# A change to a kernel

A Trainium2 kernel in raw Bass. Each change is traced through the code before it is run; then its result is given, and at the end why.

## The inputs

From the reference program:

~~~python
D_MODEL = 1024
BATCH = 1
SEQ = 256
DEPTH = 1
SSD_INNER = D_MODEL
SSD_HEAD_DIM = 64
SSD_HEADS = SSD_INNER // SSD_HEAD_DIM
SSD_GROUPS = 4
SSD_STATE = 128
SSD_CHUNK = 128
SSD_CONV = 4
SSD_BC = SSD_GROUPS * SSD_STATE
SSD_CONV_CH = SSD_INNER + 2 * SSD_BC
DT_MIN = 0.001
DT_MAX = 0.1
ATT_HEAD_DIM = 64
ATT_HEADS = D_MODEL // 128
ATT_INNER = ATT_HEADS * ATT_HEAD_DIM
Q_BLOCK = 128
N_GROUPS = 4
EXPERTS_PER_GROUP = 4
N_EXPERTS = N_GROUPS * EXPERTS_PER_GROUP
TOP_K = 2
EXPERT_FF = D_MODEL // 2
IN_SIZES = (SSD_INNER, SSD_CONV_CH, SSD_HEADS, ATT_INNER, ATT_INNER, ATT_INNER, ATT_HEADS, D_MODEL, D_MODEL)
N_IN = sum(IN_SIZES)
N_MOD = 6
DEEPNORM_ALPHA = (2 * DEPTH) ** 0.25
DEEPNORM_BETA = (8 * DEPTH) ** -0.25
LN_EPS = 1e-5
DEPTH_2 = 2
HEAD_DIM = 64
ROPE_THETA = 10000.0
NORM_EPS = 1e-6
QUERY_BLOCK = 128
N_MEM = 256
SWA_HEADS = 8
SWA_KV_HEADS = 2
SWA_WINDOW = 128
NSA_HEADS = 8
NSA_KV_GROUPS = 2
NSA_CMP_BLOCK = 32
NSA_CMP_STRIDE = 16
NSA_SEL_BLOCK = 64
def setup_inputs(seed=0):
    out = dict(first_inputs(seed))
    for name, value in second_inputs(seed + 1).items():
        if name != "x":
            out[name + "_2"] = value
    return out
def setup_inputs(seed=0):
    import zlib
    import numpy as np
    out = dict(_drawn_inputs(seed))
    spreads = {}
    factors = {'b_mod': 3.553,
     'conv_b': 5.441,
     'd_skip': 3.688,
     'ssd_norm_w': 4.55,
     'b_router_group': 6.046,
     'b_router_expert': 8.0,
     'swa_sinks_2': 3.651,
     'nsa_pe_k_2': 8.0,
     'mla_q_norm_2': 3.851,
     'norm_xattn_2': 3.464}
    for name, (base, spread) in spreads.items():
        noise = np.random.default_rng([zlib.crc32(name.encode()), seed]).standard_normal(out[name].shape)
        drawn = base * np.exp(spread * noise) if base else spread * noise
        out[name] = jnp.asarray(drawn.astype(out[name].dtype))
    for name, factor in factors.items():
        out[name] = (out[name] * factor).astype(out[name].dtype)
    return out
~~~

## The kernel

This version passes the check below. Parts that the changes do not touch are left out, as marked.

~~~python
from contextlib import ExitStack
import numpy as np
import concourse.bass as bass
from concourse import mybir
F32 = mybir.dt.float32
F32R = mybir.dt.float32r
I32 = mybir.dt.int32
ALU = mybir.AluOpType
ACT = mybir.ActivationFunctionType
AX_X = mybir.AxisListType.X
P = 128
SEQ = 256
TB = SEQ // P
D = 1024
KD = D // P
HALF = 512
LN_EPS = 1e-5
RMS_EPS = 1e-6
MASKED = 1e30
SSD_HEADS, SSD_P, SSD_GROUPS, SSD_N = 16, 64, 4, 128
# ... lines 21 to 28 left out
FF = D // 2
KF = FF // P
# ... lines 31 to 36 left out
HEADS, HD = 8, 64
# ... lines 38 to 49 left out
SLOTS = 3
SLOT = KD * HALF
# ... lines 52 to 54 left out
    def __init__(self, ap, full, free, given=0):
        self.ap, self.full, self.free, self.given = ap, full, free, given
# ... lines 57 to 59 left out
    def turn(self, name, rnd=0):
# ... lines 61 to 68 left out
    def nth(self, part, name, rnd=0):
        return self.start[part] + rnd * self.per[part] + self.uses[part].index(name) + 1
class Steps:
    def __init__(self, eng, sem):
        self.eng, self.sem, self.base, self.n, self.rnd, self.per = eng, sem, 0, 0, 0, 0
    def begin(self, rnd, per):
        self.n, self.rnd, self.per = 0, rnd, per
    def done(self, ins):
        ins.then_inc(self.sem, 1)
        self.n += 1
# ... lines 79 to 83 left out
        self.n, self.rnd, self.per = 0, 0, 0
class Named:
    def __init__(self, sem, **parts):
        self.sem, self.parts, self.start, total = sem, {}, {}, 0
# ... lines 88 to 91 left out
    def at(self, part, name, rnd=0):
# ... lines 93 to 97 left out
FIRST_CHUNKS = (MOD_FIRST + ["dtf"] + [f"xbc{i}" for i in range(4)] + ["q", "k", "v", "z0", "z1", "ga0", "ga1", "mod8", "gs0", "mod9", "att", "gs1",
# ... lines 99 to 101 left out
LAYER_CHUNKS = ([f"in{i}" for i in IN_ORDER] + ["g0", "qb", "kvb", "g1", "g2", "cmp", "g3", "g4", "g5"]
                + ["bra", "brb", "brc", "memk", "out0", "out1", "memv", "xq", "xo"]
                + [f"gu{i}" for i in range(KFF // 2)] + [f"fd{i}" for i in range(6)])
FOX_STEPS = [("fox", pp, qb) for pp in range(2) for qb in range(TB)]
SWA_STEPS = [("swa", pp, qb) for pp in range(2) for qb in range(TB)]
CMP_STEPS = [("cmp", 0, qb) for qb in range(TB)]
SEL_STEPS = [("sel", pp, qb) for pp in range(2) for qb in range(TB)]
WIN_STEPS = [("win", pp, qb) for pp in range(2) for qb in range(TB)]
# ... lines 110 to 116 stand in the diff
def chunk_size(name):
    if name.startswith("in"):
        return KD * (IN_AT[int(name[2:]) + 1] - IN_AT[int(name[2:])])
    return (KFF % KF) * D if name == "fd5" else SLOT
def step_tag(step):
    return f"{step[0]}{step[1]}{step[2]}"
def keys_of(step):
# ... lines 124 to 132 left out
def place_chunks():
    place, at, landed = {}, 0, [0] * SLOTS
    for part, (rounds, names) in PARTS.items():
        per = [0] * SLOTS
        for j, name in enumerate(names):
            per[(at + j) % SLOTS] += 16 * PIECES.get(name, 1) * (name != "unused")
        seen = [0] * SLOTS
        for j, name in enumerate(names):
            s = (at + j) % SLOTS
            seen[s] += 16 * PIECES.get(name, 1) * (name != "unused")
            place[part, name] = (s, landed[s] + seen[s], per[s])
        landed = [a + rounds * b for a, b in zip(landed, per)]
# ... lines 145 to 151 stand in the diff
        def sb(name, shape, dt=F32):
            return ctx.enter_context(nc.sbuf_tensor(name, shape, dt))
        def sem(name):
            return ctx.enter_context(nc.semaphore(name))
        ring_at = -(-nc.sbuf_base // 32) * 32
        ring = sb("ring", [P, SLOTS, SLOT])
# ... lines 158 to 240 left out
        hid_t = view(at + 4 * D, KF, P)
# ... lines 242 to 266 left out
        fox_o, fox_ot = view(at, TB, HALF), view(at + 1024, KF, SEQ)
# ... lines 268 to 279 left out
        gate_t = view(at, TB, 3 * D)
# ... lines 281 to 289 left out
        qt = view(at, 8, SEQ)
        merged = view(at, TB, D)
        at += 2048
        kt = view(at, 8, SEQ)
        kc_t = arena[:, at + 512:at + 512 + 4 * 272].rearrange("p (v g n) -> p v g n", v=2, g=2)
        at += 2048
        o_a, o_b, o_c = (view(at + 1024 * i, TB, HALF) for i in range(3))
        lat_t = view(at + 1024, 5, SEQ)
        at += 3072
        o_t = view(at, KF, SEQ)
# ... lines 300 to 316 left out
        kv_rows = h_rows
        mem_rows = h_rows
        mem_t = view(S_AT, KD, SEQ)
        assert at <= ARENA, at
        QT_AT, LAT_AT = TB * PW + TB * 3 * D + 2816, TB * PW + TB * 3 * D + 2816 + 8192
# ... lines 322 to 325 left out
        high_w = {name: (early_places if name.startswith("in") else late_places)[i % 2] for i, name in enumerate(SPLIT)}
        first_places = view_r("first_w0", S_AT - 2048, SLOT), view_r("first_w1", 0, SLOT)
        high_w.update({name: first_places[i % 2] for i, name in enumerate(FIRST_SPLIT)})
        first_high = view_r("first_high", 6 * D + CONV_TILES * SEQ, KD, SEQ)
        mix_high, mix_low = view_r("mix_high", LAT_AT, KD, SEQ), view_r("mix_low", LAT_AT + KD * SEQ, KD, SEQ)
        ROT_AT, KT_AT = QT_AT - 2816, QT_AT + 2048
        o_low = {"a": view_r("oa_low", LAT_AT - 1024, KF, SEQ), "b": view_r("ob_low", SLOT, KF, SEQ), "c": view_r("oc_low", ROT_AT, KF, SEQ)}
        o_high = {"a": view_r("oa_high", ROT_AT + 1024, KF, SEQ), "b": view_r("ob_high", KT_AT, KF, SEQ), "c": view_r("oc_high", KT_AT + 1024, KF, SEQ)}
        o_low["x"], o_high["x"] = o_low["a"], o_high["a"]
        mg_high, mem_high, hf_high = (view_r(name, v, KD, SEQ) for name, v in (("mg_high", ROT_AT), ("mem_high", KT_AT + 3072), ("hf_high", QT_AT)))
        hx_high, mem_low, h_low = mem_high, view_r("mem_low", S_AT, KD, SEQ), h_t_r
        ff_high, ff_low = view_r("ff_high", KT_AT, KFF, SEQ), view_r("ff_low", TB * PW, KFF, SEQ)
        def bank(name, first, n):
            ap = ctx.enter_context(nc.psum_tensor(f"ps_{name}", [P, n * HALF], F32))
            return Bank(ap, sem(f"{name}_full"), sem(f"{name}_free"))
        G0, G1 = bank("g0", 0, 1), bank("g1", 1, 1)
# ... lines 342 to 348 stand in the diff
                return (S, PT)[MOD_SUMMED.index(i) % 2]
            return G[i // 2 if i < len(MOD_FIRST) else i % 2]
        def mod_cols(i):
            return mod[:, i // 2, i % 2 * HALF:(i % 2 + 1) * HALF]
        def banks_of(part, tag):
            return (S, PT) if part == "layer" and tag in ASIDE else G
        M0, M1, MO, MX = (Bank(b.ap, sem(f"expert_{n}_full"), sem(f"expert_{n}_free"), given)
                          for n, b, given in (("g0", G0, 2), ("g1", G1, 2), ("o", O, 1), ("x", X, 1)))
# ... lines 357 to 382 left out
        norms = ["mix", "qn", "kvn", "mem", "xattn", "ffn"]
        x_ready = Named(sem("x_ready"), mid=(1, ["x"]), layer=(LAYERS, ["ffn"]))
        squares = Named(sem("squares"), first=(1, ["gy"]), layer=(LAYERS, norms), last=(1, ["out"]))
        var_ready = Named(sem("var_ready"), first=(1, ["h", "gy", "ln1", "h2"]), mid=(1, ["ln2"]), layer=(LAYERS, norms), last=(1, ["out"]))
        rstd_ready = Named(sem("rstd_ready"), first=(1, ["h", "gy", "ln1", "h2"]), mid=(1, ["ln2"]), layer=(LAYERS, norms), last=(1, ["out"]))
        gy_ready = sem("gy_ready")
        rows = Named(sem("rows_ready"), first=(1, ["h_left", "h_right", "gy", "mg", "h2"]),
                     layer=(LAYERS, ["mix", "swa", "nsa", "twice", "lat", "mk", "blk", "hcv", "ob", "mem", "merged", "xattn", "ffn"]))
        masked = Named(sem("scores_masked"), first=(1, [step_tag(s) for s in FOX_STEPS]), layer=(LAYERS, [step_tag(s) for s in LAYER_STEPS]))
        probs = Named(sem("probs_ready"), first=(1, [step_tag(s) for s in FOX_STEPS]), layer=(LAYERS, [step_tag(s) for s in LAYER_STEPS]))
# ... lines 393 to 400 left out
        def chunk(eng, part, name, rnd=0):
# ... lines 402 to 408 left out
        def _(pe):
# ... lines 410 to 413 left out
            def begin(part):
                per = LAYER_USES if part == "layer" else {}
# ... lines 416 to 424 left out
            def turn_rows(tag, pieces, rnd=0, size=P, ready={}):
                for r in range(0, len(pieces), 2):
                    if r // 2 in ready:
                        pe.wait_ge(*ready[r // 2])
                    b = (X, O)[r // 2 % 2]
                    claim(b, f"{tag}{r // 2}", rnd)
                    for i, piece in enumerate(pieces[r:r + 2]):
                        for tb in range(TB):
                            ins = pe.transpose(b.ap[0:size, i * SEQ + tb * P:i * SEQ + (tb + 1) * P], piece(tb), ident[:, :])
                    ins.then_inc(b.full, 1)
            def weights(part, name, k, n, rnd=0):
                if name in (SPLIT if part == "layer" else FIRST_SPLIT):
                    return split_chunk(name, k, n, rnd, part)
                return keys(chunk(pe, part, name, rnd), k, n)
# ... lines 439 to 443 left out
            def product_rows(part, name, tag, lhs, w, nk, lo, n, rnd=0, last=True, blocks=range(TB)):
                for tb in blocks:
                    b = banks_of(part, tag)[tb]
                    claim(b, tag, rnd)
                    both = passes(lhs, w)
                    for k in range(nk):
                        for i, (x, a) in enumerate(both):
                            ins = pe.matmul(b.ap[:, 0:n], x[:, k, tb * P:(tb + 1) * P], a[:, k, lo:lo + n],
                                            start=k == 0 and i == 0, stop=k == nk - 1 and i == len(both) - 1)
                    ins.then_inc(b.full, 1)
                if last:
                    used[part, name] = (b, tag)
            def product_turned(part, name, tag, rhs, w, nk, rnd=0):
                for f in range(4):
                    b = G[f // 2]
                    if f % 2 == 0:
                        claim(b, tag, rnd)
                    for k in range(nk):
                        both = passes(w, rhs)
                        for i, (a, x) in enumerate(both):
# ... lines 464 to 467 left out
                used[part, name] = (G1, tag)
            def product_wide(part, name, lhs, rnd=0):
                w = weights(part, name, KF, D, rnd)
# ... lines 471 to 512 left out
            def attention(part, steps, q, kk, v, rnd=0, width=HD, filler=None):
                for step in steps[:2]:
                    score_step(part, step, q, kk(step), rnd)
                for n, step in enumerate(steps):
                    if filler and step in FILLERS:
                        filler(FILLERS[step])
                    turn_probs(part, step, rnd)
                    if n + 2 < len(steps):
                        score_step(part, steps[n + 2], q, kk(steps[n + 2]), rnd)
                    output_step(part, step, v, rnd, width)
# ... lines 523 to 554 left out
            turn_rows("h", [lambda tb, k=k: h_rows[:, tb, k * P:(k + 1) * P] for k in range(KD)],
                      ready={0: (rows.sem, rows.at("first", "h_left")), 2: (rows.sem, rows.at("first", "h_right"))})
# ... lines 557 to 574 left out
            pe.wait_ge(O.free, O.nth("first", step_tag(FOX_STEPS[-1])))
# ... lines 576 to 634 left out
            pe.wait_ge(rows.sem, rows.at("first", "gy"))
# ... lines 636 to 641 left out
            pe.wait_ge(rows.sem, rows.at("first", "mg"))
# ... lines 643 to 649 left out
            pe.wait_ge(rows.sem, rows.at("first", "h2"))
# ... lines 651 to 697 left out
            with pe.Fori(0, n_pairs) as q:
# ... lines 699 to 705 left out
                for e in range(2):
                    lanes = slice(e * SLOT_TOKENS, (e + 1) * SLOT_TOKENS)
                    for kind, b in enumerate((M0, M1)):
# ... lines 709 to 718 left out
                for k in range(KF):
# ... lines 720 to 728 left out
                for e in range(2):
                    wd = keys(pair_weights(4 + e), KF, D)
                    lanes = slice(e * SLOT_TOKENS, (e + 1) * SLOT_TOKENS)
                    for half, y in enumerate((MO, MX)):
                        if e == 0:
                            claim(y, "out", q)
                        for k in range(KF):
                            ins = pe.matmul(y.ap[lanes, :], hid_t[:, k, lanes], wd[:, k, half * HALF:(half + 1) * HALF],
                                            start=k == 0, stop=k == KF - 1)
# ... lines 738 to 747 left out
            with pe.Fori(0, LAYERS) as l:
# ... lines 749 to 751 left out
                pe.wait_ge(rows.sem, rows.at("layer", "mix", l))
                turn_rows("mix", [lambda tb, k=k: h_rows[:, tb, k * P:(k + 1) * P] for k in range(KD)], l)
                turned("layer", "mix", 4, l)
                for i in IN_ORDER:
                    n = IN_AT[i + 1] - IN_AT[i]
                    product_rows("layer", f"in{i}", f"in{i}", (mix_high, mix_low), split_chunk(f"in{i}", KD, n, l), KD, 0, n, l)
                def gate_product(name):
                    product_rows("layer", name, name, h_t, keys(chunk(pe, "layer", name, l), KD, HALF), KD, 0, HALF, l)
                gate_product("g0")
                pe.wait_ge(rows.sem, rows.at("layer", "lat", l))
                turn_rows("lat", [lambda tb, k=k: lat[:, tb, k * P:(k + 1) * P] for k in range(5)], l)
# ... lines 763 to 765 left out
                product_rows("layer", "qb", "qb0", lat_t, w, 3, 0, HALF, l, last=False)
                product_rows("layer", "qb", "qb1", lat_t, w, 3, HALF, n - HALF, l)
                w = keys(chunk(pe, "layer", "kvb", l), 2, D)
                product_rows("layer", "kvb", "kvb0", lat_t[:, 3:5, :], w, 2, 0, HALF, l, last=False)
                product_rows("layer", "kvb", "kvb1", lat_t[:, 3:5, :], w, 2, HALF, HALF, l)
                def pair(src, lo, i):
                    return lambda tb: src[:, tb, lo + i * P:lo + (i + 1) * P]
                pe.wait_ge(rows.sem, rows.at("layer", "twice", l))
                turn_rows("nsc", [pair(kc_twice, 0, i) for i in range(4)], l)
                pe.wait_ge(rows.sem, rows.at("layer", "swa", l))
                turn_rows("swa", [pair(swa_r, 0, i) for i in range(4)] + [lambda tb: swa_r[:, tb, 512:640]], l)
                turned("layer", "swa", 3, l)
                attention("layer", SWA_STEPS, qt, lambda s: kt, lambda s, i, b: proj[:, b, C_AV + HD * (i // 2):C_AV + HD * (i // 2 + 1)], l,
                          filler=gate_product)
                pe.wait_ge(rows.sem, rows.at("layer", "nsa", l))
                turn_rows("nsr", [pair(proj, C_BQ, i) for i in range(4)], l)
                turn_rows("nsq", [pair(nsa_q, 0, i) for i in range(4)]
# ... lines 783 to 786 left out
                pe.wait_ge(rows.sem, rows.at("layer", "blk", l))
# ... lines 788 to 794 left out
                pe.wait_ge(rows.sem, rows.at("layer", "hcv", l))
# ... lines 796 to 802 left out
                for qb in range(TB):
                    tag = f"cmp0{qb}"
                    claim(S, tag, l)
                    for h in range(HEADS):
                        f, pr = divmod(h, 4)
                        ins = pe.matmul(S.ap[:, f * HALF + pr * CMP:f * HALF + (pr + 1) * CMP], qt[f * HD:(f + 1) * HD, pr, qb * P:(qb + 1) * P],
# ... lines 809 to 814 left out
                    pe.wait_ge(probs.sem, probs.at("layer", tag, l))
                    claim(PT, tag, l)
                    pe.transpose(PT.ap[:, 0:P], scores[:, n % 2, 0, 0:P], ident[:, :]).then_inc(PT.full, 1)
                    claim(O, tag, l)
                    pe.wait_ge(PT.free, PT.nth("layer", tag, l))
                    pe.matmul(O.ap[:, :], probs_t[:, 0, 0, :], cmp_v[:, :, :].rearrange("p h d -> p (h d)"), start=True, stop=True)\
                        .then_inc(O.full, 1)
                turned("layer", "nsq", 3, l)
                place_of = {"sel": (0, C_VS), "win": (1, C_VW)}
# ... lines 824 to 840 stand in the diff
                    turned("layer", f"o{name}", 2, l) if name != "c" else turned("layer", "mem", 4, l)
                    product_wide("layer", f"br{name}", (o_high[name], o_low[name]), l)
                product_turned("layer", "memk", "memk", (mem_high, mem_low), split_chunk("memk", KD, HALF, l), KD, l)
                pe.wait_ge(rows.sem, rows.at("layer", "merged", l))
                turn_rows("mg", [lambda tb, k=k: merged[:, tb, k * P:(k + 1) * P] for k in range(KD)], l)
                turned("layer", "mg", 4, l)
                for name in ["out0", "out1"]:
                    product_rows("layer", name, name, (mg_high, h_low), split_chunk(name, KD, HALF, l), KD, 0, HALF, l)
                product_rows("layer", "memv", "memv", (mem_high, mem_low), split_chunk("memv", KD, HALF, l), KD, 0, HALF, l)
                pe.wait_ge(rows.sem, rows.at("layer", "xattn", l))
                turn_rows("hx", [lambda tb, k=k: h_rows[:, tb, k * P:(k + 1) * P] for k in range(KD)], l)
                turned("layer", "hx", 4, l)
                product_turned("layer", "xq", "xq", (hx_high, h_low), split_chunk("xq", KD, HALF, l), KD, l)
                for b in G:
                    pe.wait_ge(b.free, b.nth("layer", "xq", l))
                attention("layer", X_STEPS, qt, lambda s: kt, lambda s, i, b: mem_v[:, b, i * XD:(i + 1) * XD], l, XD)
                pe.wait_ge(O.free, O.nth("layer", step_tag(X_STEPS[-1]), l))
                turn_rows("ox", [lambda tb, k=k: o_a[:, tb, k * P:(k + 1) * P] for k in range(KF)], l)
                turned("layer", "ox", 2, l)
                product_wide("layer", "xo", (o_high["x"], o_low["x"]), l)
                pe.wait_ge(rows.sem, rows.at("layer", "ffn", l))
                turn_rows("hf", [lambda tb, k=k: h_rows[:, tb, k * P:(k + 1) * P] for k in range(KD)], l)
# ... lines 863 to 867 left out
                for c in range(6):
                    w = split_chunk(f"fd{c}", KF if c < 5 else KFF - 20, D, l)
                    for k in range(4 * c, min(4 * c + 4, KFF)):
                        if k % 2 == 0:
                            pe.wait_ge(ff_low_ready, l * (KFF // 2) + k // 2 + 1)
                        for tb, b in enumerate((S, PT)):
                            for half in range(2):
                                for i, (a, x) in enumerate(passes((ff_high, ff_low), w)):
# ... lines 876 to 886 left out
        def _(sync):
            last = [None] * SLOTS
            def sources(part, name, rnd):
# ... lines 890 to 914 left out
                w, lo, n = {"qb": ("mla_w_q_b_2", 0, HEADS * MLA_QK), "kvb": ("mla_w_kv_b_2", 0, D), "bra": ("w_br_a_2", 0, D),
                            "brb": ("w_br_b_2", 0, D), "brc": ("w_br_c_2", 0, D), "out": ("w_out_2", i * HALF, HALF),
                            "memk": ("w_xkv_2", 0, HALF), "memv": ("w_xkv_2", HALF, HALF), "xq": ("w_xq_2", 0, HALF),
# ... lines 918 to 920 left out
            def load(part, name, rnd=0):
                slot, before = PLACE[part, name][0], last[PLACE[part, name][0]]
# ... lines 923 to 932 left out
                elif part == "layer" and name in PAIRED:
                    dst = ring[:, slot, :].rearrange("p (k r f d) -> p k f r d", k=KD, f=2, d=HD)
                    src = pieces[0].rearrange("p k (f r d) -> p k f r d", f=2, d=HD)
                    dsts, pieces = ([v[:, k, f] for k in range(KD) for f in range(2)] for v in (dst, src))
# ... lines 937 to 943 left out
                last[slot] = (part, name, rnd)
# ... lines 945 to 947 left out
            for name, use, rnd in last:
# ... lines 949 to 956 left out
            def load_pair(p, q):
                for j, name in enumerate(PAIR_CHUNKS):
# ... lines 959 to 1029 left out
        def _(act):
# ... lines 1031 to 1039 left out
            for dst, src in ((bias24[:, 0:SSD_HEADS], "dt_bias"), (bias24[:, SSD_HEADS:], "forget_b"), (a_log_b[:, :], "a_log"),
                             (d_skip_b[:, :], "d_skip"), (route_b[:, 0:N_GROUPS], "b_router_group"), (route_b[:, N_GROUPS:], "b_router_expert")):
                act.dma_start(dst, t[src].broadcast_to([P, dst.shape[1]])).then_inc(in_vec, 16)
# ... lines 1043 to 1051 left out
            def take(part, name, dst, func=ACT.Copy, scale=1.0, rnd=0):
                for i, b in enumerate(banks_of(part, name)):
                    d = dst(i)
                    act.wait_ge(b.full, b.nth(part, name, rnd))
                    src = b.ap[:, 0:d.free_size()]
                    if len(d.shape) == 3:
                        src = src.rearrange("p (a n) -> p a n", n=d.shape[2])
                    act.activation(d, src, func, scale=scale).then_inc(b.free, 1)
            def square_rows(part, name, src, junk, rnd=0):
                act.activation(junk(0), src(0), ACT.Square, accum_out=square_sum[:, 0:1])
                act.activation(junk(1), src(1), ACT.Square, accum_out=square_sum[:, 1:2]).then_inc(squares.sem, 1)
# ... lines 1063 to 1069 left out
            def turned_high(tag, tiles, dst, rnd, gains=None):
                for k in range(tiles):
                    b, i = (X, O)[k // 2 % 2], k % 2
                    if i == 0:
                        act.wait_ge(b.full, b.nth("layer", f"{tag}{k // 2}", rnd))
                    if gains is not None:
                        ins = act.activation(dst[:, k, :], b.ap[:, i * SEQ:(i + 1) * SEQ], ACT.Copy, scale=gains[:, k:k + 1])
                    elif i == 1:
                        ins = act.activation(dst[:, k - 1:k + 1, :], b.ap[:, :].rearrange("p (k n) -> p k n", n=SEQ), ACT.Copy)
                    if i == 1:
                        ins.then_inc(x_high.sem, 1)
# ... lines 1081 to 1090 left out
            def attention(part, steps, rnd=0, filler=None, between={}):
                exp_step(part, steps[0], rnd)
                for n, step in enumerate(steps):
                    if n + 1 < len(steps):
                        exp_step(part, steps[n + 1], rnd)
                    if filler and step in FILLERS:
                        filler(FILLERS[step])
                    kb = keys_of(step) // P
                    act.wait_ge(PT.full, PT.nth(part, step_tag(step), rnd))
                    act.activation(probs_t[:, :, 0:kb, :], PT.ap[:, :].rearrange("p (i b n) -> p i b n", i=4, b=2)[:, :, 0:kb, :], ACT.Copy)\
                        .then_inc(PT.free, 1)
                    if n in between:
                        between[n]()
# ... lines 1104 to 1110 left out
            make_high("xbc1", 0, (rows.sem, rows.at("first", "h_right")), part="first")
# ... lines 1112 to 1131 left out
            for i in range(2):
                for tb, b in enumerate(G):
# ... lines 1134 to 1140 left out
            def take_gate_half(name, tb):
                b, i = G[tb], int(name[2:])
                act.wait_ge(b.full, b.nth("first", name))
                act.activation(gate_ssd[:, tb, i * HALF:(i + 1) * HALF], b.ap[:, :], ACT.Tanh, scale=0.5).then_inc(b.free, 1)
            attention("first", FOX_STEPS, filler=lambda half: take_gate_half(*half))
            copy_turned("first", "fox", 2, lambda r: fox_ot[:, 2 * r:2 * r + 2, :])
# ... lines 1147 to 1161 left out
            for i, name in enumerate(["ln1_g", "ln1_b", "ln2_g", "ln2_b"]):
# ... lines 1163 to 1172 left out
            def take_tokens(at_q):
                for j, b in enumerate((MO, MX)):
# ... lines 1175 to 1179 left out
            with act.Fori(0, n_pairs) as q:
# ... lines 1181 to 1185 left out
                for half, b in enumerate((MO, MX)):
                    act.wait_ge(b.full, b.nth("moe", "out", q))
                    act.activation(pair_y[:, 0, half * HALF:(half + 1) * HALF], b.ap[:, :], ACT.Copy).then_inc(b.free, 1)
            with act.Fori(0, LAYERS) as l:
# ... lines 1190 to 1197 left out
                def done(tag):
                    b = banks_of("layer", tag)[1]
                    return b.full, b.nth("layer", tag, l)
                make_high("in1", l, (last_used, l + 1))
                act.wait_ge(x_ready.sem, x_ready.start["layer"] + l)
# ... lines 1203 to 1205 left out
                turned_high("mix", KD, mix_high, l, g_col[:, G_MIX:])
                for at_i, i in enumerate(IN_ORDER):
# ... lines 1208 to 1210 left out
                for b in G:
                    act.wait_ge(b.free, b.nth("layer", "in5", l))
                square_rows("layer", "qn", lambda tb: proj[:, tb, C_QA:C_KV], lambda tb: lat[:, tb, 0:MLA_Q], l)
                act.wait_ge(var_ready.sem, var_ready.at("layer", "qn", l))
                square_rows("layer", "kvn", lambda tb: proj[:, tb, C_KV:C_KR], lambda tb: lat[:, tb, MLA_Q:], l)
                act.activation(branch_g[:, :, :], proj[:, :, C_BG:C_QA], ACT.Tanh, scale=0.5).then_inc(bg_tanhed, 1)
                def take_gate(name):
                    i = int(name[1:])
                    take("layer", name, lambda tb: gate_t[:, tb, i * HALF:(i + 1) * HALF], ACT.Tanh, 0.5, l)
# ... lines 1220 to 1222 left out
                take("layer", "kvb0", lambda tb: kv_rows[:, tb, 0:HALF], rnd=l)
                take("layer", "kvb1", lambda tb: kv_rows[:, tb, HALF:], rnd=l)
                copy_turned("layer", "nsc", 2, lambda r: kc_t[:, r, :, 0:SEQ], l)
                copy_turned("layer", "swa", 3, lambda r: qt[:, 2 * r:2 * r + 2, :] if r < 2 else kt[:, 0:1, :], l)
                attention("layer", SWA_STEPS, l, take_gate)
                copy_turned("layer", "nsr", 2, lambda r: qt[:, 2 * r:2 * r + 2, :], l)
                copy_turned("layer", "nsq", 3, lambda r: qt[:, 4 + 2 * r:6 + 2 * r, :] if r < 2 else kt[:, 0:2, :], l)
# ... lines 1230 to 1234 left out
                    tag = f"cmp0{qb}"
                    n = masked.parts["layer"].index(tag)
                    act.wait_ge(masked.sem, masked.at("layer", tag, l))
                    act.activation(scores[:, n % 2, 0, 0:P], scores[:, n % 2, 0, 0:P], ACT.Exp, scale=-1.0).then_inc(cmp_exp, 1)
                take_gate("g4")
                for qb in range(TB):
# ... lines 1241 to 1252 stand in the diff
                square_rows("layer", "mem", lambda tb: mem_rows[:, tb, :], lambda tb: mem_t[:, :, :].rearrange("p k n -> p (k n)")[:, tb * D:(tb + 1) * D], l)
                turned_high("mem", KD, mem_high, l, g_col[:, G_MEM:])
                make_high("memk", l, done("brb1"))
                make_high("out0", l, done("brc1"))
                take("layer", "memk", lambda j: kt[:, 2 * j:2 * j + 2, :], rnd=l)
                turned_high("mg", KD, mg_high, l)
                make_high("out1", l, done("memk"))
                make_high("memv", l, done("out0"))
                for b in banks_of("layer", "out1"):
                    act.wait_ge(b.free, b.nth("layer", "out1", l))
                square_rows("layer", "xattn", lambda tb: x_rows[:, tb, :], lambda tb: h_rows[:, tb, :], l)
                make_high("xq", l, done("out1"))
                take("layer", "memv", lambda tb: mem_v[:, tb, :], rnd=l)
                turned_high("hx", KD, hx_high, l, g_col[:, G_XATTN:])
                make_high("xo", l, done("memv"))
                take("layer", "xq", lambda j: qt[:, 2 * j:2 * j + 2, :], rnd=l)
                attention("layer", X_STEPS, l)
                make_high("gu0", l, done("xq"))
                turned_high("ox", KF, o_high["x"], l)
                for b in banks_of("layer", "xo1"):
                    act.wait_ge(b.free, b.nth("layer", "xo1", l))
                square_rows("layer", "ffn", lambda tb: x_rows[:, tb, :], lambda tb: h_rows[:, tb, :], l)
                make_high("gu1", l, done("xo1"))
                turned_high("hf", KD, hf_high, l, g_col[:, G_FFN:])
                def hidden_high(c):
                    act.wait_ge(G1.free, G1.nth("layer", f"gu{c}", l))
                    act.activation(ff_high[:, 2 * c:2 * c + 2, :], ff_t[:, 2 * c:2 * c + 2, :], ACT.Copy).then_inc(ff_high_ready, 1)
                for c in range(KFF // 2):
                    act.wait_ge(G0.full, G0.nth("layer", f"gu{c}", l))
                    act.activation(ff_tmp[:, c % 2, :], G0.ap[:, :], ACT.Tanh, scale=0.5).then_inc(gate_tanhed, 1)
# ... lines 1283 to 1289 left out
            square_rows("last", "out", lambda tb: x_rows[:, tb, :], lambda tb: h_rows[:, tb, :])
            act.dma_start(x_gain[:, :], t["norm_final_2"].rearrange("(a n) -> a n", a=1).broadcast_to([P, D])).then_inc(in_ln, 16)
        @block.vector
        def _(dve):
# ... lines 1294 to 1304 left out
            def turned_low(tag, tiles, dst, high, rnd, gains=None, whole=None):
                for k in range(tiles):
                    b, i = (X, O)[k // 2 % 2], k % 2
                    if i == 0:
                        dve.wait_ge(x_high.sem, x_high.at("layer", f"{tag}{k // 2}", rnd))
                        if whole is not None:
                            dve.tensor_tensor(whole[:, k:k + 2, :], b.ap[:, :].rearrange("p (k n) -> p k n", n=SEQ), over(gains[:, k:k + 2], SEQ), ALU.mult)
                    if gains is not None:
                        ins = dve.scalar_tensor_tensor(dst[:, k, :], b.ap[:, i * SEQ:(i + 1) * SEQ], gains[:, k:k + 1],
                                                       high[:, k, :].bitcast(F32), ALU.mult, ALU.subtract)
                    elif i == 1:
                        ins = dve.tensor_tensor(dst[:, k - 1:k + 1, :], b.ap[:, :].rearrange("p (k n) -> p k n", n=SEQ),
                                                high[:, k - 1:k + 1, :].bitcast(F32), ALU.subtract)
                    if i == 1:
                        ins.then_inc(b.free, 1)
            def make_low(name, part="layer", rnd=0):
                n, slot = chunk_size(name), PLACE[part, name][0]
                dve.wait_ge(high_ready.sem, high_ready.at(part, name, rnd))
                dve.tensor_tensor(ring_r[:, slot, 0:n], ring[:, slot, 0:n], high_w[name][:, 0:n].bitcast(F32), ALU.subtract).then_inc(low_ready.sem, 1)
            def rms_rows(part, name, n, eps, src, dst, rnd=0):
                dve.wait_ge(squares.sem, squares.at(part, name, rnd))
                dve.tensor_scalar(var_in[:, :], square_sum[:, :], 1.0 / n, eps, ALU.mult, ALU.add).then_inc(var_ready.sem, 1)
                dve.wait_ge(rstd_ready.sem, rstd_ready.at(part, name, rnd))
                for tb in range(TB):
                    ins = dve.tensor_scalar(dst(tb), src(tb), rstd[:, tb:tb + 1], None, ALU.mult)
                return ins
            def layer_norm(part, name, src, dst):
                for tb in range(TB):
                    for half in range(2):
                        st.done(dve.bn_stats(bn[:, tb, half, :], src[:, tb, half * HALF:(half + 1) * HALF]))
# ... lines 1335 to 1339 left out
            def layer_norm_end(part, name, src, dst):
                dve.wait_ge(rstd_ready.sem, rstd_ready.at(part, name))
                for tb in range(TB):
                    st.done(dve.tensor_scalar(dst[:, tb, :], src[:, tb, :], mean_var[:, tb, 0:1], rstd[:, tb:tb + 1], ALU.subtract, ALU.mult))
# ... lines 1344 to 1348 left out
            def mask_step(part, step, rnd=0):
                kind, pp, qb = step
                tag, nk = step_tag(step), keys_of(step)
                n = masked.parts[part].index(tag)
                scale = {"mla": MLA_QK, "x": XD}.get(kind, HD) ** -0.5
# ... lines 1354 to 1359 left out
                else:
                    m = causal[:, P:SEQ] if qb == 0 else windowed[:, :] if kind == "swa" else causal[:, :]
# ... lines 1362 to 1365 left out
                if kind == "swa":
# ... lines 1367 to 1401 left out
            def attention(part, steps, dst, rnd=0, gate=None, width=HD, end=None, between={}):
                for step in steps[:2]:
                    mask_step(part, step, rnd)
                for n, step in enumerate(steps):
                    if n + 2 < len(steps):
                        mask_step(part, steps[n + 2], rnd)
                    ins = finish_step(part, step, dst(step), rnd, gate(step) if gate else None, width)
                    if ins is not None:
                        if end and n == len(steps) - 1:
                            ins.then_inc(end, 1)
                        else:
                            st.done(ins)
                            st.settle()
                    if n in between:
                        between[n]()
# ... lines 1417 to 1446 left out
            for half, name in enumerate(("h_left", "h_right")):
# ... lines 1448 to 1452 left out
                scale_shift(h_rows[:, :, cols], mod[:, 1, cols], mod[:, 0, cols]).then_inc(rows.sem, 1)
# ... lines 1454 to 1581 left out
            for r in range(4):
# ... lines 1583 to 1585 left out
                src = b.ap[:, :].rearrange("p (h d) -> p h d", d=SSD_P)
                dve.wait_ge(b.full, b.nth("first", f"xs{r}"))
                st.done(dve.tensor_copy(xs[:, tb, hs, :], src))
                dve.tensor_tensor(xdt[:, tb, hs, :], src, over(dt_a[:, 0, tb, hs], SSD_P), ALU.mult).then_inc(b.free, 1)
# ... lines 1590 to 1619 left out
            rms_rows("first", "gy", D, LN_EPS, lambda tb: ssd_y[:, tb, :], lambda tb: ssd_y[:, tb, :]).then_inc(rows.sem, 1)
# ... lines 1621 to 1630 left out
            dve.tensor_tensor(gate_att[:, :, :], gate_att[:, :, :], gate_ssd[:, :, :], ALU.add).then_inc(rows.sem, 1)
# ... lines 1632 to 1658 left out
            scale_shift(h_rows[:, :, :], mod[:, 4, :], mod[:, 3, :]).then_inc(rows.sem, 1)
# ... lines 1660 to 1769 left out
            with dve.Fori(0, LAYERS) as l:
# ... lines 1771 to 1778 left out
                rms_rows("layer", "mix", D, RMS_EPS, lambda tb: x_rows[:, tb, :], lambda tb: h_rows[:, tb, :], l).then_inc(rows.sem, 1)
# ... lines 1780 to 1782 left out
                turned_low("mix", KD, mix_low, mix_high, l, g_col[:, G_MIX:], h_t)
                make_low("in0", rnd=l)
                make_low("in2", rnd=l)
                make_low("in3", rnd=l)
                def rope(pieces, half, cos, sin):
                    at_t, made = 0, []
                    for dst, src, tb in pieces:
                        nh = src.shape[1]
                        tmp = rope_tmp[:, 0, at_t:at_t + nh * 2 * half].rearrange("p (h d) -> p h d", h=nh)
                        at_t += nh * 2 * half
                        st.done(dve.tensor_tensor(tmp[:, :, 0:half], src[:, :, half:], across(sin(tb, 0), nh), ALU.mult))
                        st.done(dve.tensor_tensor(tmp[:, :, half:], src[:, :, 0:half], across(sin(tb, 1), nh), ALU.mult))
                        made.append(tmp)
                    st.settle()
                    for dst, src, tb in pieces:
                        for i in range(2):
                            part = slice(i * half, (i + 1) * half)
                            st.done(dve.tensor_tensor(dst[:, :, part], src[:, :, part], across(cos(tb), src.shape[1]), ALU.mult))
                    st.settle()
                    for (dst, src, tb), tmp in zip(pieces, made):
# ... lines 1803 to 1806 left out
                for b in G:
                    dve.wait_ge(b.free, b.nth("layer", "in0", l))
                rope([(by_head(swa_r[:, tb, :]), by_head(proj[:, tb, 0:C_AV]), tb) for tb in range(TB)], hh, cos64, sin64).then_inc(rows.sem, 1)
                make_low("in4", rnd=l)
                make_low("in5", rnd=l)
                for b in G:
                    dve.wait_ge(b.free, b.nth("layer", "in4", l))
                dve.wait_ge(rows.sem, rows.at("layer", "swa", l))
                rope([(by_head(nsa_q[:, tb, :]), by_head(proj[:, tb, C_BQ:C_KC]), tb) for tb in range(TB)]
                     + [(by_head(nsa_k[:, tb, 0:P]), by_head(proj[:, tb, C_KS:C_VS]), tb) for tb in range(TB)]
                     + [(by_head(nsa_k[:, tb, P:]), by_head(proj[:, tb, C_KW:C_VW]), tb) for tb in range(TB)], hh, cos64, sin64).then_inc(rows.sem, 1)
# ... lines 1818 to 1820 left out
                ins.then_inc(rows.sem, 1)
                st.done(rms_rows("layer", "qn", MLA_Q, RMS_EPS, lambda tb: proj[:, tb, C_QA:C_KV], lambda tb: lat[:, tb, 0:MLA_Q], l))
                rms_rows("layer", "kvn", MLA_KV, RMS_EPS, lambda tb: proj[:, tb, C_KV:C_KR], lambda tb: lat[:, tb, MLA_Q:], l).then_inc(rows.sem, 1)
# ... lines 1824 to 1828 left out
                for b in G:
                    dve.wait_ge(b.free, b.nth("layer", "kvb1", l))
                dve.wait_ge(rows.sem, rows.at("layer", "nsa", l))
# ... lines 1832 to 1838 left out
                for tb in range(TB):
                    k = heads96(mla_k[:, tb, :])
                    st.done(dve.tensor_copy(k[:, :, 0:HD], kv_rows[:, tb, :].rearrange("p (h d) -> p h d", d=P)[:, :, 0:HD]))
# ... lines 1842 to 1844 left out
                ins.then_inc(rows.sem, 1)
                attention("layer", SWA_STEPS, crossed(o_a), l)
# ... lines 1847 to 1849 left out
                for v in range(2):
                    for half in range(2):
                        lanes = slice(HD * half, HD * half + HD)
                        for hi in range(2):
                            src = kc_t[lanes, v, :, 16 * hi:16 * hi + SEQ].rearrange("p g (n j a) -> p j g n a", j=8, a=2)[:, :, :, :, half]
                            pos = g_col[lanes, G_PEK + 16 * v + 8 * hi:G_PEK + 16 * v + 8 * hi + 8]
                            ins = dve.tensor_tensor(cmp_blk[lanes, v, 8 * hi:8 * hi + 8, :].rearrange("p j (g n) -> p j g n", g=2), src,
# ... lines 1857 to 1859 left out
                ins.then_inc(rows.sem, 1)
# ... lines 1861 to 1864 left out
                dve.tensor_copy(cmp_hv[:, :, :, :], cmp_h[:, 3].unsqueeze(2).broadcast_to([HD, 2, HEADS // 2, CMP])).then_inc(rows.sem, 1)
# ... lines 1866 to 1896 left out
                    dve.tensor_tensor(s8, s8, over(rden[:, n % 2, :], CMP), ALU.mult).then_inc(probs.sem, 1)
                for qb in range(TB):
                    dve.wait_ge(O.full, O.nth("layer", f"cmp0{qb}", l))
                    g0 = branch_g[:, qb, :].rearrange("p (h b) -> p h b", b=3)[:, :, 0]
                    dve.tensor_tensor(o_b[:, qb, :].rearrange("p (h d) -> p h d", d=HD), O.ap[:, :].rearrange("p (h d) -> p h d", d=HD),
                                      over(g0, HD), ALU.mult).then_inc(O.free, 1)
                dve.wait_ge(O.free, O.nth("layer", "cmp01", l))
# ... lines 1904 to 1926 stand in the diff
                        make_low("brc", rnd=l)
                        rms_rows("layer", "mem", D, RMS_EPS, lambda tb: mem_rows[:, tb, :], lambda tb: mem_rows[:, tb, :], l).then_inc(rows.sem, 1)
                    if j == 1:
                        turned_low("mem", KD, mem_low, mem_high, l, g_col[:, G_MEM:])
                        make_low("memk", rnd=l)
                ins.then_inc(rows.sem, 1)
                make_low("out0", rnd=l)
                turned_low("mg", KD, h_low, mg_high, l)
                make_low("out1", rnd=l)
                for i in range(2):
                    for tb, b in enumerate(banks_of("layer", f"out{i}")):
                        x = x_rows[:, tb, i * HALF:(i + 1) * HALF]
                        dve.wait_ge(b.full, b.nth("layer", f"out{i}", l))
                        dve.scalar_tensor_tensor(x, b.ap[:, 0:HALF], 0.5, x, ALU.mult, ALU.add).then_inc(b.free, 1)
                    if i == 0:
                        make_low("memv", rnd=l)
                rms_rows("layer", "xattn", D, RMS_EPS, lambda tb: x_rows[:, tb, :], lambda tb: h_rows[:, tb, :], l).then_inc(rows.sem, 1)
                make_low("xq", rnd=l)
                turned_low("hx", KD, h_low, hx_high, l, g_col[:, G_XATTN:])
                make_low("xo", rnd=l)
                attention("layer", X_STEPS, lambda s: o_a[:, s[2], :].rearrange("p (i d) -> p i d", d=XD), l, None, XD)
                make_low("gu0", rnd=l)
                turned_low("ox", KF, o_low["x"], o_high["x"], l)
                for half in range(2):
                    for tb, b in enumerate(banks_of("layer", f"xo{half}")):
# ... lines 1952 to 1954 left out
                rms_rows("layer", "ffn", D, RMS_EPS, lambda tb: x_rows[:, tb, :], lambda tb: h_rows[:, tb, :], l).then_inc(rows.sem, 1)
                make_low("gu1", rnd=l)
                turned_low("hf", KD, h_low, hf_high, l, g_col[:, G_FFN:])
# ... lines 1958 to 1961 left out
                for c in range(KFF // 2):
                    dve.wait_ge(gate_tanhed, l * (KFF // 2) + c + 1)
                    dve.scalar_tensor_tensor(ff_tmp[:, 2 + c % 2, :], ff_tmp[:, c % 2, :], 1.0, G0.ap[:, :], ALU.add, ALU.mult).then_inc(G0.free, 1)
                    dve.wait_ge(G1.full, G1.nth("layer", f"gu{c}", l))
                    dve.wait_ge(G0.free, G0.nth("layer", f"gu{c}", l))
                    dve.tensor_tensor(ff_t[:, 2 * c:2 * c + 2, :].rearrange("p k n -> p (k n)"), ff_tmp[:, 2 + c % 2, :], G1.ap[:, :], ALU.mult)\
                        .then_inc(G1.free, 1)
                    make_low(SPLIT[SPLIT.index(f"gu{c}") + 2], rnd=l)
# ... lines 1970 to 1972 left out
                for c in range(2, 6):
                    make_low(f"fd{c}", rnd=l)
                for tb, b in enumerate((S, PT)):
# ... lines 1976 to 1984 left out
            rms_rows("last", "out", D, RMS_EPS, lambda tb: x_rows[:, tb, :], lambda tb: h_rows[:, tb, :]).then_inc(last_rows, 1)
# ... lines 1986 to 2012 left out
~~~

## The check

Each version is built for the chip and then run in the instruction-level simulator with its race detector on. The run must end, and the outputs must be finite and agree with the reference within bounds. A version can fail by a data race, a semaphore race, a deadlock, NaN or inf, wrong values, a read of memory that it has not written, or a refusal by the build. The simulator fills memory that was never written with NaN and refuses most reads of bytes that still belong to an earlier tile.

## Change 1, to the kernel above

~~~diff
--- before.py
+++ after.py
@@ -110,7 +110,7 @@
 MLA_STEPS = [("mla", pp, qb) for pp in range(2) for qb in range(TB)]
 X_STEPS = [("x", 0, qb) for qb in range(TB)]
 LAYER_STEPS = SWA_STEPS + CMP_STEPS + SEL_STEPS + WIN_STEPS + MLA_STEPS + X_STEPS
-FILLERS = {("fox", 0, 0): ("gs0", 0), ("fox", 0, 1): ("gs0", 1), ("swa", 0, 0): "g1", ("sel", 0, 0): "g5"}
+FILLERS = {("fox", 0, 0): ("gs0", 0), ("fox", 0, 1): ("gs0", 1), ("swa", 0, 0): "g1", ("sel", 0, 0): "g5", ("mla", 0, 1): "bra0", ("mla", 1, 0): "bra1"}
 FIRST_SPLIT = [f"xbc{i}" for i in range(4)] + ["q", "k", "v", "z0", "z1", "ga0", "ga1"]
 SPLIT = [f"in{i}" for i in IN_ORDER] + ["bra", "brb", "brc", "memk", "out0", "out1", "memv", "xq", "xo"] + [f"gu{i}" for i in range(KFF // 2)] + [f"fd{i}" for i in range(6)]
 SPLIT_X = [f"{tag}{i}" for tag, n in (("mix", 4), ("oa", 2), ("ob", 2), ("oc", 2), ("mem", 4), ("mg", 4), ("hx", 4), ("ox", 2), ("hf", 4)) for i in range(n)]
@@ -145,7 +145,7 @@
         at += rounds * len(names)
     return place
 PLACE = place_chunks()
-LAYER_USES = {"G0": 34, "G1": 34, "S": 27, "P": 27, "O": 44, "X": 28}
+LAYER_USES = {"G0": 35, "G1": 35, "S": 26, "P": 26, "O": 44, "X": 28}
 LAYER_DVE_STEPS = 132
 def two_blocks(nc, t, out):
     with ExitStack() as ctx, nc.allow_non_contiguous_dma(reason="small vectors turned onto partitions"):
@@ -342,7 +342,7 @@
         S, PT = bank("s", 2, 2), bank("p", 4, 2)
         O, X = bank("o", 6, 1), bank("x", 7, 1)
         G, BANKS = (G0, G1), {"G0": G0, "G1": G1, "S": S, "P": PT, "O": O, "X": X}
-        ASIDE = ("bra1", "brb1", "brc1", "out1", "memv", "xo1")
+        ASIDE = ("brb1", "brc1", "out1", "memv", "xo1")
         MOD_ORDER = range(len(MOD_FIRST))
         def mod_bank(i):
             if i in MOD_SUMMED:
@@ -824,17 +824,23 @@
                 attention("layer", SEL_STEPS + WIN_STEPS, qt[:, 4:8, :], lambda s: kt[:, place_of[s[0]][0]:place_of[s[0]][0] + 1, :],
                           lambda s, i, b: proj[:, b, place_of[s[0]][1] + HD * (i // 2):place_of[s[0]][1] + HD * (i // 2 + 1)], l, filler=gate_product)
                 pe.wait_ge(rows.sem, rows.at("layer", "mk", l))
+                pe.wait_ge(O.free, O.nth("layer", step_tag(SWA_STEPS[-1]), l))
+                turn_rows("oa", [lambda tb, k=k: o_a[:, tb, k * P:(k + 1) * P] for k in range(KF)], l)
                 turn_rows("mq", [lambda tb, h=h: mla_q[:, tb, h * MLA_QK:(h + 1) * MLA_QK] for h in range(HEADS)], l, MLA_QK)
                 turn_rows("mk", [lambda tb, h=h: mla_k[:, tb, h * MLA_QK:(h + 1) * MLA_QK] for h in range(HEADS)], l, MLA_QK)
                 turned("layer", "mk", 4, l)
-                attention("layer", MLA_STEPS, qt, lambda s: kt, lambda s, i, b: kv_rows[:, b, (4 * s[1] + i) * P + HD:(4 * s[1] + i + 1) * P], l)
-                for name, src in (("a", o_a), ("b", o_b), ("c", o_c)):
+                def branch_half(name):
+                    half = int(name[-1])
+                    product_rows("layer", "bra", name, (o_high["a"], o_low["a"]), weights("layer", "bra", KF, D, l), KF, half * HALF, HALF, l, last=half == 1)
+                attention("layer", MLA_STEPS, qt, lambda s: kt, lambda s, i, b: kv_rows[:, b, (4 * s[1] + i) * P + HD:(4 * s[1] + i + 1) * P], l,
+                          filler=branch_half)
+                for name, src in (("b", o_b), ("c", o_c)):
                     if name == "b":
                         pe.wait_ge(rows.sem, rows.at("layer", "ob", l))
                     else:
-                        pe.wait_ge(O.free, O.nth("layer", step_tag((SWA_STEPS if name == "a" else MLA_STEPS)[-1]), l))
+                        pe.wait_ge(O.free, O.nth("layer", step_tag(MLA_STEPS[-1]), l))
                     turn_rows(f"o{name}", [lambda tb, k=k, s=src: s[:, tb, k * P:(k + 1) * P] for k in range(KF)], l)
-                for name in "abc":
+                for name in "bc":
                     if name == "c":
                         pe.wait_ge(rows.sem, rows.at("layer", "mem", l))
                         turn_rows("mem", [lambda tb, k=k: mem_rows[:, tb, k * P:(k + 1) * P] for k in range(KD)], l)
@@ -1241,12 +1247,13 @@
                     act.wait_ge(PT.full, PT.nth("layer", f"cmp0{qb}", l))
                     act.activation(probs_t[:, 0, 0, :], PT.ap[:, 0:P], ACT.Copy).then_inc(PT.free, 1)
                 attention("layer", SEL_STEPS + WIN_STEPS, l, take_gate)
+                turned_high("oa", KF, o_high["a"], l)
                 copy_turned("layer", "mq", 4, lambda r: qt[0:MLA_QK, 2 * r:2 * r + 2, :], l, MLA_QK)
                 copy_turned("layer", "mk", 4, lambda r: kt[0:MLA_QK, 2 * r:2 * r + 2, :], l, MLA_QK)
                 attention("layer", MLA_STEPS, l, between={0: lambda: make_high("bra", l), 2: lambda: make_high("brb", l)})
                 act.wait_ge(O.full, O.nth("layer", step_tag(MLA_STEPS[-1]), l))
                 act.dma_start(mem_rows[:, :, :], t["mem_2"][0].rearrange("(b p) n -> p b n", p=P)).then_inc(in_mem, 16)
-                for name in "abc":
+                for name in "bc":
                     turned_high(f"o{name}", KF, o_high[name], l)
                 make_high("brc", l, done("bra1"))
                 act.wait_ge(in_mem, 16 + l * 16)
@@ -1904,23 +1911,28 @@
                 def branch(i):
                     return lambda s: branch_g[:, s[2], :].rearrange("p (f a r b) -> p f a r b", f=2, a=2, b=3)[:, :, s[1], :, i]
                 attention("layer", SEL_STEPS + WIN_STEPS, crossed(o_b), l, lambda s: branch(1 if s[0] == "sel" else 2)(s), end=rows.sem)
+                turned_low("oa", KF, o_low["a"], o_high["a"], l)
+                def gate_branch(j, half):
+                    name = f"br{'abc'[j]}{half}"
+                    for tb, b in enumerate(banks_of("layer", name)):
+                        g = gate_t[:, tb, j * D + half * HALF:j * D + (half + 1) * HALF]
+                        dve.wait_ge(b.full, b.nth("layer", name, l))
+                        dve.scalar_tensor_tensor(g, g, 1.0, b.ap[:, 0:HALF], ALU.add, ALU.mult).then_inc(b.free, 1)
                 attention("layer", MLA_STEPS, lambda s: o_c[:, s[2], s[1] * SEQ:(s[1] + 1) * SEQ].rearrange("p (i d) -> p i d", d=HD), l,
-                          between={1: lambda: make_low("bra", rnd=l)})
-                for name in "abc":
+                          between={0: lambda: make_low("bra", rnd=l), 1: lambda: gate_branch(0, 0), 2: lambda: gate_branch(0, 1)})
+                for name in "bc":
                     turned_low(f"o{name}", KF, o_low[name], o_high[name], l)
                 make_low("brb", rnd=l)
-                for j, name in enumerate("abc"):
+                for j in (1, 2):
                     for half in range(2):
-                        for tb, b in enumerate(banks_of("layer", f"br{name}{half}")):
+                        gate_branch(j, half)
+                        for tb, b in enumerate(banks_of("layer", f"br{'abc'[j]}{half}")):
                             m = merged[:, tb, half * HALF:(half + 1) * HALF]
-                            g = gate_t[:, tb, j * D + half * HALF:j * D + (half + 1) * HALF]
-                            dve.wait_ge(b.full, b.nth("layer", f"br{name}{half}", l))
-                            dve.scalar_tensor_tensor(m if j == 0 else g, g, 1.0, b.ap[:, 0:HALF], ALU.add, ALU.mult).then_inc(b.free, 1)
-                            if j:
-                                dve.wait_ge(b.free, b.nth("layer", f"br{name}{half}", l))
-                                ins = dve.tensor_tensor(m, m, g, ALU.add)
-                                if (j, half, tb) != (2, 1, 1):
-                                    st.done(ins)
+                            first, g = (gate_t[:, tb, i * D + half * HALF:i * D + (half + 1) * HALF] for i in (0, j))
+                            dve.wait_ge(b.free, b.nth("layer", f"br{'abc'[j]}{half}", l))
+                            ins = dve.tensor_tensor(m, first if j == 1 else m, g, ALU.add)
+                            if (j, half, tb) != (2, 1, 1):
+                                st.done(ins)
                     if j == 1:
                         st.settle()
                     if j == 0:
~~~

### Trace

1. The diff, hunk by hunk.
   - `FILLERS` gains ("mla",0,1): "bra0" and ("mla",1,0): "bra1".
   - `LAYER_USES` goes to G0/G1 35 and S/P 26. O and X stay at 44 and 28.
   - `ASIDE` loses "bra1", so `banks_of` gives that product G0/G1 instead of S/PT.
   - PE: the "oa" row transposes move before "mq". `branch_half` becomes the filler of the MLA attention. The later transpose and product loops lose "a".
   - ACT: `turned_high("oa")` moves before the copy of "mq". The later loop covers "bc".
   - DVE: `turned_low("oa")` moves before MLA. `gate_branch` is new. `make_low("bra")` goes to between 0, and the gates of branch a go to between 1 and 2. The turned loop covers "bc", and the branch loop becomes `for j in (1, 2)`.

2. Bank counts. bra1 was one use of S and one of PT, and becomes one use each of G0 and G1: 34+1=35 and 27-1=26. The uses of X and O only change order. The constants agree.

3. Do the "oa" transposes have their inputs? PE waits for `O.nth(step_tag(SWA_STEPS[-1]))`, the last SWA output. `turn_rows` takes four pieces in pairs, X for oa0 and O for oa1. ACT's `turned_high` waits b.full and increments x_high twice. DVE's `turned_low` waits x_high oa0 and oa1 and increments b.free. All three engines place oa after WIN and before mq, so the order of uses agrees.

4. The removed iteration for "a" also removed `turned("layer","oa",2,l)`. Does anything replace it before bra0 reads `o_high["a"]` and `o_low["a"]`? mq0 and mq1 claim X and O again; the body of `claim` is left out, but each claim reuses a bank whose previous use DVE frees in `turned_low("oa")`. `turned("layer","mk",4,l)` follows with still later uses. On the printed shape that covers the a operands.

5. Space of the a operands. o_low["a"] is at LAT_AT-1024, which is where o_t sits: QT_AT + 2048 + 2048 + 3072 = QT_AT + 7168 = LAT_AT - 1024. o_high["a"] is at ROT_AT+1024, inside the 2816 elements before QT_AT. The places of mla_q and mla_k are in lines left out, so an overlap with them cannot be settled here.

6. MLA fillers, run by hand. The steps are 00, 01, 10, 11.
   - PE n=0: probs of 00, scores of 10, output of 00. PE n=1: the filler bra0 needs the low part of bra.
   - ACT n=0: exp of 01, copy of PT 00, then `make_high("bra")`.
   - DVE n=0: mask of 10, finish of 00, then `make_low("bra")`. It needs only output 00, which PE issued before the filler, and ACT's high part. No cycle arises.
   - PE n=1 goes on with probs of 01, scores of 11, output of 01. DVE n=1: mask of 11, finish of 01, `gate_branch(0,0)`, which frees G0/G1.
   - PE n=2: bra1 claims G0/G1 after those frees, then output of 10. DVE n=2: finish of 10, `gate_branch(0,1)`.
   The filler sequence closes without a hang. `make_high("bra")` and `make_high("brb")` take alternate places of `late_places`, since the names are neighbours in SPLIT.

7. Operands of `gate_branch`: g is SBUF in and out, b.ap is the one PSUM tensor input. That respects the VectorE limit of one tensor input from PSUM. The later add m = first + g is SBUF only. Is `first` visible to the add? For half 0 it was written with a G free increment at bra0, and the wait for G free at brb0 asks for a later count. For half 1 the increment was G free at bra1, which the same brb0 waits already passed. Both are covered by completed increments.

8. DVE step count. Before, j=1 gave 4 `st.done` and j=2 gave 3. Now the same 7 are made. `LAYER_DVE_STEPS = 132` can stay.

9. The tail of the branch loop. The hunk keeps `if j == 0:` as its last line, and the body is printed next: `make_low("brc", rnd=l)` and `rms_rows("layer", "mem", ...).then_inc(rows.sem, 1)`. The loop is now `for j in (1, 2)`. Does that body still run at any j? j=1: the test is false. j=2: the test is false. Nothing printed in the new DVE code issues these two elsewhere; `between` holds only make_low("bra") and the two gates. So the brc low part is never made, and the rows increment "mem" is never made.

10. Who waits for them? The layer list of rows is mix 1, swa 2, nsa 3, twice 4, lat 5, mk 6, blk 7, hcv 8, ob 9, mem 10, merged 11, xattn 12, ffn 13. In round 0 DVE brings the layer share to 9 with `end=rows.sem`. PE, in `for name in "bc"`, finishes brb and at name "c" runs `pe.wait_ge(rows.sem, rows.at("layer", "mem", l))`, share 10.

11. Can "merged" stand in for the missing increment? It comes after the loop. At j=1 DVE finishes the brb gates and adds, settles, and enters `turned_low("mem")`, which waits x_high for mem0. ACT raises mem0 in `turned_high("mem")` after X.full of mem0, and PE raises that only in `turn_rows("mem")`, behind the wait for share 10. So PE waits for DVE, DVE for ACT, ACT for PE. rows stays at share 9.

12. Could ACT stop earlier? `make_high("brc", l, done("bra1"))` waits G1 at bra1, which is met. `square_rows("mem")` needs no DVE result after the DMA. ACT then blocks at X.full of mem0. The stop is the same in layer round 0 on any schedule.

13. Weighing. The dead `if j == 0:` body is certain and control-flow only: it leaves PE, ACT and DVE in a ring of waits. The unprinted placement of mla_q and mla_k against the early oa buffers is only a possible race, with no printed evidence. The forecast is a hang in the first layer round, after the brb products.

Verdict before the run: it deadlocks (chance of passing: 2 in 100).

### Result

The version deadlocked.

~~~text
DeadlockException: Deadlock detected!
simulate(): machine quiescent with 10 timeline(s) still parked — deadlock:
  Core 0: DVE waits for ACT, ACT waits for PE, PE waits for DVE.
  The program has branches, so an instruction said to be still to come may never run.
  Core 0: DVE is stuck at I-8643 (TensorScalarPtr, kernel.py:1320): x_high (Sem153) is 10 and must be >= 11. ACT I-6247 (Activation, kernel.py:1082) adds 1 on each pass of its loop, and ACT is stuck in that loop at I-6726; 27 more instructions would add to it.
  Core 0: ACT is stuck at I-6726 (Activation, kernel.py:1082): x_full (Sem110) is 33 and must be >= 34. PE I-1759 (Matmult, kernel.py:751) adds 1 on each pass of its loop, and PE is stuck in that loop at I-3187; 27 more instructions would add to it.
  Core 0: PE is stuck at I-3187 (RegisterAlu, just before kernel.py:433): rows_ready (Sem178) is 14 and must be >= 15. DVE I-7873 (TensorScalarPtr, kernel.py:1336) adds 1 on each pass of its loop, and DVE is stuck in that loop at I-8643; 11 more instructions would add to it.
  Core 0: PL is stuck at I-5923 (TensorTensor, kernel.py:1021): var_ready (Sem175) is 8 an
~~~

## Trying a fix

Steps 9 to 11 found this fault: the dead `if j == 0:` body omits rows increment mem. The first part has 5 increments, so PE needs 5+10=15 and sees 14; DVE lacks x_high 11 and ACT lacks x_full 34. The message is cut at PL.

~~~diff
--- before.py
+++ after.py
@@ -1924,4 +1924,6 @@
                     turned_low(f"o{name}", KF, o_low[name], o_high[name], l)
                 make_low("brb", rnd=l)
+                make_low("brc", rnd=l)
+                rms_rows("layer", "mem", D, RMS_EPS, lambda tb: mem_rows[:, tb, :], lambda tb: mem_rows[:, tb, :], l).then_inc(rows.sem, 1)
                 for j in (1, 2):
                     for half in range(2):
@@ -1936,7 +1938,4 @@
                     if j == 1:
                         st.settle()
-                    if j == 0:
-                        make_low("brc", rnd=l)
-                        rms_rows("layer", "mem", D, RMS_EPS, lambda tb: mem_rows[:, tb, :], lambda tb: mem_rows[:, tb, :], l).then_inc(rows.sem, 1)
                     if j == 1:
                         turned_low("mem", KD, mem_low, mem_high, l, g_col[:, G_MEM:])
~~~

Making brc low and the mem rows before the loop restores both increments in the order brb, brc and ob, mem, merged. ACT needs only bra1, already gated, and the mem_2 load, so DVE waits for nothing that needs a brb gate. The seven `st.done` calls stay. The remaining risk is a hidden overlap of the early oa operands with the left-out places of mla_q and mla_k, or a race after the former stop. Chance of passing: 80 in 100.

The patched version passed the check.

The run confirms that the two calls, issued once per layer round, let the whole program finish; it does not settle a chip, where the patched version was not run. "ACT needs only bra1" is too narrow: `make_high("brc", ...)` likely needs the loaded `brc` chunk too, and DVE also waits for rstd_ready. The patch cures the fault, adds no extra wait and keeps the early `bra` work. No printed place needs the same mend.

## Why change 1 failed

The rule comes from the code: an increment guarded by a loop value that no longer occurs is never emitted, and a later increment of the same semaphore cannot replace it when it is ordered behind the blocked wait. Before the change, `enumerate("abc")` gave j = 0, so both calls ran.

A chip would hang too: the Trainium skill's page on debugging hangs names unsatisfiable semaphore waits as a cause, and this wait is in the program. That was not run.

The trace in hindsight. The forecast was right, and by the true cause: step 9 found the dead body, and steps 10 and 11 built the ring that the message prints. Share 9 of step 11 is the layer part alone, without the first part's 5.

The trace did not follow Pool, which also parks: var_ready is 8, which is 4 + 1 plus mix, qn and kvn. Steps 4 and 5 rested partly on the left-out body of `claim` and the unprinted places of mla_q and mla_k. The patched version keeps the early "oa" transposes and the same operand buffers, so those doubts found no fault in the simulator; the chip stays unsettled.

To carry over. When a change takes a value out of a loop's range, check every `if` on the loop variable in its body: for each semaphore increment under a value that no longer occurs, find who waits for it.
